# A change to a kernel

A Trainium2 kernel in raw Bass. Each change is traced through the code before it is run; then its result is given, and at the end why.

## The inputs

From the reference program:

~~~python
D_MODEL = 1024
BATCH = 1
SEQ = 512
DEPTH = 2
N_EVEN = (DEPTH + 1) // 2
N_ODD = DEPTH // 2
MEM_LEN = 256
NORM_EPS = 1e-6
MLA_HEADS = 8
MLA_NOPE = 64
MLA_ROPE = 32
MLA_QK = MLA_NOPE + MLA_ROPE
MLA_V = 64
MLA_Q_RANK = 384
MLA_KV_RANK = 256
ROPE_BASE = 10000.0
Q_BLOCK = 128
RW_HEADS = 8
RW_HEAD = 64
RW_DIM = RW_HEADS * RW_HEAD
RW_DECAY_LORA = 64
RW_AAA_LORA = 64
RW_GATE_LORA = 128
RW_LN_EPS = 64e-5
MLA_IN = MLA_Q_RANK + MLA_KV_RANK + MLA_ROPE
RW_IN = 3 * RW_DIM + RW_DECAY_LORA + RW_AAA_LORA + RW_GATE_LORA
EVEN_IN = MLA_IN + RW_IN
EVEN_MIX = MLA_HEADS * MLA_V + RW_DIM
SSM_INNER = 2 * D_MODEL
SSM_HEAD = 64
SSM_HEADS = SSM_INNER // SSM_HEAD
SSM_GROUPS = 4
SSM_STATE = 128
SSM_CONV = 4
SSM_CHUNK = 256
SSM_CONV_DIM = SSM_INNER + 2 * SSM_GROUPS * SSM_STATE
ODD_IN = SSM_INNER + SSM_CONV_DIM + SSM_HEADS
X_HEADS = 4
X_HEAD = 128
X_DIM = X_HEADS * X_HEAD
FFN_HIDDEN = -((-8 * D_MODEL) // (3 * 256)) * 256
CHUNK = 64
HEAD_DIM = 64
H_SPARSE = 8
def setup_inputs(seed=0):
    out = dict(first_inputs(seed))
    for name, value in second_inputs(seed + 1).items():
        if name != "x":
            out[name + "_2"] = value
    return out
def setup_inputs(seed=0):
    import zlib
    import numpy as np
    out = dict(_drawn_inputs(seed))
    spreads = {}
    factors = {'mla_q_norm': 6.497,
     'mla_kv_norm': 4.877,
     'mla_q_hnorm': 6.539,
     'mla_k_hnorm': 7.034,
     'rw_a0': 2.773,
     'rw_ln_b': 4.328,
     'ssm_conv_b': 2.854,
     'xa_norm_x': 6.011,
     'xa_norm_mem': 4.43,
     'xa_q_hnorm': 6.008,
     'xa_k_hnorm': 6.376,
     'mod_b_2': 4.435,
     'norm1_g_2': 7.006,
     'norm2_g_2': 5.481,
     'forget_bias_2': 2.905,
     'conv_b_2': 8.0,
     'final_g_2': 2.729}
    for name, (base, spread) in spreads.items():
        noise = np.random.default_rng([zlib.crc32(name.encode()), seed]).standard_normal(out[name].shape)
        drawn = base * np.exp(spread * noise) if base else spread * noise
        out[name] = jnp.asarray(drawn.astype(out[name].dtype))
    for name, factor in factors.items():
        out[name] = (out[name] * factor).astype(out[name].dtype)
    return out
~~~

## The kernel

This version passes the check below. Parts that the changes do not touch are left out, as marked.

~~~python
from contextlib import ExitStack
import numpy as np
import concourse.bass as bass
from concourse import mybir
F32 = mybir.dt.float32
F32R = mybir.dt.float32r
I32 = mybir.dt.int32
ALU = mybir.AluOpType
ACT = mybir.ActivationFunctionType
AX = mybir.AxisListType.X
ds = bass.ds
P = 128
S = 512
ST = S // P
# ... lines 15 to 90 left out
        self.PS = ctx.enter_context(nc.psum_tensor("banks", [P, 8, 512], F32))
# ... lines 92 to 96 left out
        self.H = self.view(A_H, 8, 512)
# ... lines 98 to 181 left out
class Opened:
# ... lines 183 to 193 left out
    def scalar(self, act):
        for s in range(self.N):
# ... lines 196 to 198 left out
            act.activation(self.weights(s, 0), self.source(s), ACT.Copy).then_inc(self.rounded, 1)
    def pool(self, pool):
        for s in range(self.N):
            pool.wait_ge(self.rounded, s + 1)
            pool.tensor_tensor(self.weights(s, 1), self.source(s), self.weights(s, 0), ALU.subtract).then_inc(
                self.k.slices_split, 1)
class Stream:
# ... lines 206 to 210 left out
        for job, finish, hi, lo in jobs:
# ... lines 212 to 224 left out
    def bank(self, q, j):
        job, c = self.chunks[q][:2]
        if job.tokens:
            return self.k.PS[:, q % 2 * 4 + j, 0:job.widths[c]]
        return self.k.PS[0:min(P, job.widths[c] - j * P), q % 2 * 4 + j, :]
# ... lines 230 to 249 left out
        for s, (q, job, c, t, finish, hi, lo) in enumerate(self.slices):
# ... lines 251 to 278 left out
    def round_slice(self, act, s):
# ... lines 280 to 285 left out
        act.activation(self.weights(s, 0), self.source(s), ACT.Copy).then_inc(self.rounded, 1)
    def rest_of_slice(self, pool, s):
        pool.wait_ge(self.rounded, s - self.opened + 1)
        pool.tensor_tensor(self.weights(s, 1), self.source(s), self.weights(s, 0), ALU.subtract).then_inc(
# ... lines 290 to 364 left out
    flush, rate, after = None, 2, None
# ... lines 366 to 388 left out
    def __init__(self, dst, after=None, flush=None, side=None, beside=None):
        self.dst, self.after, self.flush, self.side, self.beside = dst, after, flush, side, beside
# ... lines 391 to 411 left out
class Halves:
    def __init__(self, T, src, hi, lo, after=None):
        self.T, self.src, self.hi, self.lo, self.after = T, src, hi, lo, after
# ... lines 415 to 418 left out
    def scalar(self, act, q, c):
        for t in range(self.T):
            act.activation(self.hi(t), self.src(t), ACT.Copy).then_inc(self.rounded, 1)
            yield
    def vector(self, dve, link, q, c):
        for t in range(self.T):
            dve.wait_ge(self.rounded, t + 1)
            dve.tensor_tensor(self.lo(t), self.src(t), self.hi(t), ALU.subtract).then_inc(self.halved, 1)
# ... lines 427 to 433 left out
class Rms:
    def __init__(self, k, T, src, gain, halves, squares_at, n_squares, rows_at, tmp, n_tmp, dim, shift=None):
        self.k, self.T, self.src, self.gain, self.shift, self.turn = k, T, src, gain, shift, 0
        self.split = halves is not None
# ... lines 438 to 480 left out
        self.bank = bank
# ... lines 482 to 486 left out
    def spread_roots(self, pe, bank):
        self.rows = bank
        pe.wait_ge(self.inverted, self.turn + 1)
        for i in range(ST):
            m = pe.matmul(bank[:, i * P:(i + 1) * P], self.root[:, i:i + 1].to_broadcast([P, P]), self.k.ident, start=True,
# ... lines 492 to 496 left out
    def round(self, act, t):
        act.wait_ge(self.scaled, self.tiles(t + 1))
        src = self.tmp(t % self.n_tmp)
        if self.shift is None:
            ins = act.activation(self.hi(t), src, ACT.Copy)
# ... lines 502 to 504 left out
    def rest(self, dve, t):
        dve.wait_ge(self.rounded, self.tiles(t + 1))
        src = self.tmp(t % self.n_tmp)
        if self.shift is None:
            ins = dve.tensor_tensor(self.lo(t), src, self.hi(t), ALU.subtract)
        else:
            ins = dve.scalar_tensor_tensor(out=self.lo(t), in0=src, scalar=self.shift(t), in1=self.hi(t), op0=ALU.add,
                                           op1=ALU.subtract)
# ... lines 513 to 545 left out
class RowsLater(Rms):
    BESIDE = 3
    def __init__(self, k, T, src, gain, halves, squares_at, n_squares, rest_at, tmp, n_tmp, dim, heads_dim):
        super().__init__(k, T, src, gain, halves, squares_at, n_squares, rest_at, tmp, n_tmp, dim)
# ... lines 550 to 586 left out
class AddToX(Finish):
# ... lines 588 to 593 left out
        self.k, self.rms, self.gate, self.after, self.flush, self.rms_later = k, rms, gate, after, flush, rms_later
# ... lines 595 to 639 left out
    def vector(self, dve, link, q, c):
        for j in range(self.job.tiles(c)):
            self.stream.await_tile(dve, q, j)
            x, bank = self.k.X[:, self.first(c) + j, :], self.stream.bank(q, j)
            if self.gate is None:
# ... lines 645 to 658 left out
class Rider:
# ... lines 660 to 706 left out
    def multiply(self, pe, i, bank):
        pe.wait_ge(self.summed, i + 1)
        for j in range(4):
            m = pe.transpose(bank[:, j * P:(j + 1) * P], self.sum[:, j * P:(j + 1) * P], self.k.ident)
# ... lines 711 to 713 left out
class Gates(Finish):
# ... lines 715 to 717 left out
    def of(self, stream, job):
        super().of(stream, job)
# ... lines 720 to 742 left out
class Forget:
# ... lines 744 to 749 left out
    def signals(self, st):
        self.step, self.ready, self.bent, self.summed, self.staged, self.turned, self.rounded, self.done = st.signals(8)
# ... lines 752 to 767 left out
    def vector(self, dve, _link, q, c):
# ... lines 769 to 776 left out
        dve.tensor_tensor(self.a, self.a, self.b, ALU.subtract).then_inc(self.ready, 1)
        link.mark(dve.memset(self.sums, 0.0))
        dve.tensor_tensor(self.pick, self.k.ident[:, 0:8], self.k.ident[:, self.LOW:self.LOW + 8], ALU.add)
# ... lines 780 to 787 left out
    def turn(self, pe, bank):
        self.turn_bank = bank
        pe.wait_ge(self.staged, 1)
        for t in range(ST):
            m = pe.transpose(self.turn_bank[:, t * P:(t + 1) * P], self.sums[:, t, :], self.k.ident)
        m.then_inc(self.turned, 1)
    def round(self, act):
        act.wait_ge(self.turned, 1)
        act.activation(self.rows, self.turn_bank, ACT.Copy).then_inc(self.rounded, 1)
    def rest(self, dve):
        dve.wait_ge(self.rounded, 1)
        low = slice(self.LOW, self.LOW + 8)
        dve.tensor_tensor(self.rows[low, :], self.turn_bank[low, :], self.rows[low, :], ALU.subtract).then_inc(self.done, 1)
    def more(self, block):
        pass
class Head:
    def __init__(self, q, k, v, mask, keys, forget=None, number=0):
# ... lines 805 to 811 stand in the diff
        self.dk, self.dv, self.key_tiles, self.masked = dk, dv, key_tiles, masked
        self.per, self.units, self.all_keys = P // dv, len(heads) * ST, key_tiles(ST - 1)
        n, take = self.all_keys * P, Region(k, work_at)
        self.qT, self.kT = [take(S) for _ in range(2)], [take(n) for _ in range(2)]
        self.prob, self.probT = ([take(n) for _ in range(2)] for _ in range(2))
        self.sm = [take(n) for _ in range(2)] if masked else None
        self.out_tiles = [take(ST, P) for _ in range(2)]
        self.top, self.total, self.inv = take(8), take(8), take(8)
        self.end = take.at
    def signals(self, st):
        (self.q_turned, self.q_ready, self.k_turned, self.k_ready, self.scored, self.peaked, self.exped, self.p_turned,
         self.p_taken, self.mixed, self.out_done, self.o_turned, self.o_rounded, self.o_ready, self.step) = st.signals(15)
# ... lines 824 to 834 left out
    def new_keys(self, h):
        return h == 0 or self.heads[h].keys != self.heads[h - 1].keys
    def bank(self, n):
        return self.k.PS[:, n, :]
    def turned_o(self, u):
        h, t = divmod(u, ST)
        return h // self.per - 1 if t == 2 and h % self.per == 0 and h >= self.per else None
    def turn_q(self, pe, h):
        if h >= 1:
            pe.wait_ge(self.q_ready, h)
        for t in range(ST):
            m = pe.transpose(self.bank(self.QB)[0:self.dk, t * P:(t + 1) * P], self.heads[h].q[:, t, :], self.k.ident)
        m.then_inc(self.q_turned, 1)
# ... lines 848 to 855 stand in the diff
            m = pe.transpose(self.bank(self.KB)[0:self.dk, t * P:(t + 1) * P], self.heads[h].k[:, t, :], self.k.ident)
        m.then_inc(self.k_turned, 1)
    def await_scores_bank(self, pe, u):
        if u >= 2 and self.masked:
            pe.wait_ge(self.peaked, u - 1)
        elif u >= 2:
            pe.wait_ge(self.exped, u - 1)
    def scores(self, pe, u):
        h, t = divmod(u, ST)
        n, keys = self.keys(u), self.heads[h].keys
        if t == 0:
            pe.wait_ge(self.q_ready, h + 1)
            pe.wait_ge(self.k_ready, keys + 1)
        self.await_scores_bank(pe, u)
        pe.matmul(self.bank(self.SB[u % 2])[:, 0:n], self.qT[h % 2][0:self.dk, t * P:(t + 1) * P],
                  self.kT[keys % 2][0:self.dk, 0:n], start=True, stop=True).then_inc(self.scored, 1)
    def turn_p(self, pe, u):
# ... lines 873 to 875 left out
        for c in range(self.keys(u) // P):
            m = pe.transpose(self.bank(self.TB[u % 2])[:, c * P:(c + 1) * P], self.prob[u % 2][:, c * P:(c + 1) * P],
                             self.k.ident)
        m.then_inc(self.p_turned, 1)
    def mix(self, pe, u):
        h, t = divmod(u, ST)
        n = self.keys(u) // P
        pe.wait_ge(self.p_taken, u + 1)
        if u >= 2:
# ... lines 885 to 897 stand in the diff
        self.turn_k(pe, 0)
    def first_scores(self, pe):
        self.scores(pe, 0)
        self.scores(pe, 1)
    def tensor(self, pe):
        self.k.keep_busy(pe, self.SB[0], self.idle_first)
# ... lines 904 to 907 left out
    def go_on(self, pe):
        H = len(self.heads)
        for u in range(self.units):
            h, t = divmod(u, ST)
            if t == 0 and h + 1 < H:
                self.turn_q(pe, h + 1)
                if self.new_keys(h + 1):
                    self.turn_k(pe, h + 1)
            if u + 2 < self.units:
                self.scores(pe, u + 2)
            self.turn_p(pe, u)
            if u >= 1:
# ... lines 920 to 927 stand in the diff
        self.k.keep_busy(pe, self.TB[0], 6)
    def take_q(self, act, h):
        act.wait_ge(self.q_turned, h + 1)
        if h >= 2:
            act.wait_ge(self.scored, (h - 1) * ST)
        act.activation(self.qT[h % 2][0:self.dk, :], self.bank(self.QB)[0:self.dk, :], ACT.Copy,
                       scale=-self.scale).then_inc(self.q_ready, 1)
    def take_k(self, act, h):
        n, keys = self.all_keys * P, self.heads[h].keys
# ... lines 937 to 939 left out
        act.activation(self.kT[keys % 2][0:self.dk, :], self.bank(self.KB)[0:self.dk, 0:n],
                       ACT.Copy).then_inc(self.k_ready, 1)
    def exps(self, act, u):
# ... lines 943 to 946 left out
        src = self.sm[u % 2] if self.masked else self.bank(self.SB[u % 2])
        act.activation(self.prob[u % 2][:, 0:n], src[:, 0:n], ACT.Exp, bias=self.top[:, u % 8:u % 8 + 1],
                       scale=-1.0, accum_out=self.total[:, u % 8:u % 8 + 1]).then_inc(self.exped, 1)
    def take_p(self, act, u):
        n = self.keys(u)
        act.wait_ge(self.p_turned, u + 1)
        if u >= 2:
            act.wait_ge(self.mixed, u - 1)
# ... lines 955 to 961 stand in the diff
    def scalar(self, act, q, c):
        self.begin_scalar(act)
        self.go_on_scalar(act)
        yield
    def go_on_scalar(self, act):
        H = len(self.heads)
        self.exps(act, 0)
        for u in range(self.units):
            h, t = divmod(u, ST)
            if u + 1 < self.units:
                self.exps(act, u + 1)
            if t == 0 and h + 1 < H:
                self.take_q(act, h + 1)
                if self.new_keys(h + 1):
                    self.take_k(act, h + 1)
            self.take_p(act, u)
            if self.turned_o(u - 1) is not None:
                self.round_o(act, self.turned_o(u - 1))
        if self.opens:
            self.opens.scalar(act)
        self.round_o(act, H // self.per - 1)
    def rest_q(self, dve, h):
        pass
    def rest_k(self, dve, h):
        pass
    def peak(self, dve, u):
        n, top = self.keys(u), self.top[:, u % 8:u % 8 + 1]
# ... lines 989 to 991 left out
        scores = self.bank(self.SB[u % 2])[:, 0:n]
# ... lines 993 to 998 left out
    def invert(self, dve, link, u):
        dve.wait_ge(self.exped, u + 1)
        link.mark(dve.reciprocal(self.inv[:, u % 8:u % 8 + 1], self.total[:, u % 8:u % 8 + 1]))
    def out(self, dve, link, u):
        h, t = divmod(u, ST)
        p, part = divmod(h, self.per)
        if t == 0 and part == 0 and p >= 2:
            dve.wait_ge(self.o_turned, p - 1)
# ... lines 1007 to 1017 stand in the diff
        self.rest_k(dve, 0)
        self.peak(dve, 0)
        self.peak(dve, 1)
        self.go_on_vector(dve, link)
        yield
    def go_on_vector(self, dve, link):
        H = len(self.heads)
        for u in range(self.units):
            h, t = divmod(u, ST)
            if u >= 1:
                self.invert(dve, link, u - 1)
            if u + 2 < self.units:
                self.peak(dve, u + 2)
            if u >= 1:
# ... lines 1032 to 1039 stand in the diff
        self.out(dve, link, self.units - 1)
        self.rest_o(dve, H // self.per - 1)
class StackedHeads(Attend):
    ASIDE = 16
    def __init__(self, k, heads, scale, split_at, work_at, few_at, out_tiles, twice, hi, lo, aside):
        self.k, self.heads, self.scale, self.hi, self.lo, self.aside = k, heads, scale, hi, lo, aside
        self.dk = self.dv = HD
        self.key_tiles, self.masked, self.per = (lambda t: t + 1), True, 2
# ... lines 1048 to 1051 left out
        self.sm, self.prob, self.probT = ([take(S) for _ in range(2)] for _ in range(3))
        few = Region(k, few_at)
        self.top, self.total, self.inv = few(8), few(8), few(8)
        self.out_tiles, (self.q_twice, self.k_twice) = out_tiles, twice
    def signals(self, st):
        super().signals(st)
# ... lines 1058 to 1073 left out
    def pool(self, pool):
        for h in range(1, len(self.heads)):
            self.stage_q(pool, h)
            if self.new_keys(h):
                self.stage_k(pool, h)
    def turn_q(self, pe, h):
        if h >= 1:
# ... lines 1081 to 1101 stand in the diff
        if t == 0:
            pe.wait_ge(self.q_ready, h + 1)
            pe.wait_ge(self.k_ready, head.keys + 1)
            if head.forget:
                pe.wait_ge(head.forget.done, 1)
        self.await_scores_bank(pe, u)
        bank, q = self.bank(self.SB[u % 2])[:, 0:n], slice(t * P, (t + 1) * P)
# ... lines 1109 to 1122 left out
    def take_q(self, act, h):
# ... lines 1124 to 1126 left out
        act.activation(self.qs[h % 2], self.bank(self.QB), ACT.Copy, scale=-self.scale).then_inc(self.q_rounded, 1)
        if h * ST == self.ASIDE + ST:
            self.aside.round(act)
    def take_k(self, act, h):
        keys = self.heads[h].keys
# ... lines 1132 to 1134 left out
        act.activation(self.kh[keys % 2], self.bank(self.KB), ACT.Copy).then_inc(self.k_rounded, 1)
    def rest_q(self, dve, h):
        dve.wait_ge(self.q_rounded, h + 1)
        low = slice(HD, P)
        dve.scalar_tensor_tensor(out=self.qs[h % 2][low, :], in0=self.bank(self.QB)[low, :], scalar=-self.scale,
                                 in1=self.qs[h % 2][low, :], op0=ALU.mult, op1=ALU.subtract).then_inc(self.q_ready, 1)
        if h * ST == self.ASIDE + ST:
            self.aside.rest(dve)
    def rest_k(self, dve, h):
        keys = self.heads[h].keys
        dve.wait_ge(self.k_rounded, keys + 1)
        dve.tensor_tensor(self.kl[keys % 2], self.bank(self.KB), self.kh[keys % 2], ALU.subtract).then_inc(self.k_ready, 1)
class Gated(Finish):
    def __init__(self, k, hid_hi, hid_lo, sg_at, rider, rider0, after=None, flush=None):
        self.k, self.hi, self.lo, self.after, self.flush = k, hid_hi, hid_lo, after, flush
# ... lines 1150 to 1174 left out
    def scalar(self, act, q, c):
# ... lines 1176 to 1182 left out
        for p in range(2):
            act.wait_ge(self.made, 2 * c + p + 1)
            act.activation(self.hi(2 * c + p), self.slot(c, p), ACT.Copy).then_inc(self.rounded, 1)
        yield
        yield from self.rider.scalar(act, self.rider0 + c, self.rider0 + c == 11)
    def vector(self, dve, link, q, c):
# ... lines 1189 to 1197 left out
        for p in range(2):
            dve.wait_ge(self.rounded, 2 * c + p + 1)
            dve.tensor_tensor(self.lo(2 * c + p), self.slot(c, p), self.hi(2 * c + p), ALU.subtract).then_inc(self.halved, 1)
        yield
        yield from self.rider.vector(dve, link, self.rider0 + c, self.k.PS[:, q % 2 * 4, :])
class Convolved(Finish):
    def __init__(self, k, l, tile0, hid_hi, hid_lo, cv_at, sg_at, after=None, flush=None):
        self.k, self.l, self.tile0, self.hi, self.lo, self.after, self.flush = k, l, tile0, hid_hi, hid_lo, after, flush
# ... lines 1206 to 1216 left out
    def scalar(self, act, q, c):
# ... lines 1218 to 1233 left out
        for p in range(2):
            act.wait_ge(self.made, 2 * c + p + 1)
            act.activation(self.hi(2 * c + p), self.cv[:, p, :], ACT.Copy).then_inc(self.rounded, 1)
# ... lines 1237 to 1242 left out
    def vector(self, dve, link, q, c):
# ... lines 1244 to 1262 left out
        for p in range(2):
            dve.wait_ge(self.rounded, 2 * c + p + 1)
            dve.tensor_tensor(self.lo(2 * c + p), self.cv[:, p, :], self.hi(2 * c + p), ALU.subtract).then_inc(self.halved, 1)
        yield
class Mixed(Finish):
    def __init__(self, k, xbc, sg_at, after=None, flush=None, tile0=0, before=None):
        self.tile0, self.before = tile0, before
        self.k, self.xbc, self.sg, self.after, self.flush = k, xbc, k.view(sg_at, 4, S), after, flush
# ... lines 1271 to 1324 left out
    def __init__(self, k, y, sg_at, norms, after=None, flush=None):
        self.k, self.y, self.sg, self.norms, self.after, self.flush = k, y, k.view(sg_at, 4, S), norms, after, flush
# ... lines 1327 to 1385 left out
    def __init__(self, G, after=None, flush=None):
        self.G, self.after, self.flush = G, after, flush
# ... lines 1388 to 1398 left out
class MixBranches(Finish):
    def __init__(self, G, first, hi, lo, after=None, flush=None):
        self.G, self.first, self.hi, self.lo, self.after, self.flush = G, first, hi, lo, after, flush
# ... lines 1402 to 1409 left out
    def scalar(self, act, q, c):
# ... lines 1411 to 1413 left out
        for j in range(4):
            n = 4 * c + j
            act.wait_ge(self.made, n + 1)
            act.activation(self.hi(n), self.G[:, n, :], ACT.Copy).then_inc(self.rounded, 1)
            if j % 2:
                yield
    def vector(self, dve, link, q, c):
# ... lines 1421 to 1434 left out
        for j in range(4):
            n = 4 * c + j
            dve.wait_ge(self.rounded, n + 1)
            dve.tensor_tensor(self.lo(n), self.G[:, n, :], self.hi(n), ALU.subtract).then_inc(self.halved, 1)
            if j % 2:
                yield
def inverse_root(dve, link, v, r, t, done=None):
    link(dve.reciprocal(r, r))
    refine_root(dve, link, v, r, t, done)
def refine_root(dve, link, v, r, t, done=None):
# ... lines 1445 to 1447 left out
    if done is None:
        link(ins)
    else:
        ins.then_inc(done, 1)
def norm(k, src, T, group, dst, sq, n_sq, ones, dim, eps=EPS, width=S, gain=None, shift=None, r=None, eps_op=ALU.add):
    assert shift is None
# ... lines 1454 to 1457 left out
    with k.stage() as st:
        squared, summed, mean_ready, root_ready, sq_free, step, rr, done = st.signals(8)
# ... lines 1460 to 1463 left out
        def apply(dve, link, g):
            dve.wait_ge(root_ready, g + 1)
            inverse_root(dve, link, mean(g % 2), r(g % 2), r(2)[:, 0:width])
            for t in range(g * group, (g + 1) * group):
                if dst(t) is not src(t):
# ... lines 1469 to 1474 left out
                ins.then_inc(done, 1)
# ... lines 1476 to 1494 left out
        def _(dve):
            link = Link(dve, step)
            for g in range(G):
                dve.wait_ge(sq_free, (g + 1) * group)
                if g >= 2:
                    dve.wait_ge(done, (g - 1) * group)
# ... lines 1501 to 1504 left out
def setup(k):
    nc, dram, PS = k.nc, k.dram, k.PS
    k.ident, k.ones = k.const(P), k.const(P)
# ... lines 1508 to 1560 left out
    with k.stage() as st:
# ... lines 1562 to 1567 left out
        for name, ap, n in rows:
            done = 0
            while done < n:
                m = min(n - done, P - at_row % P)
                ROWS.append((at_row // P, at_row % P, m, ap[done:done + m, :]))
                at_row, done = at_row + m, done + m
# ... lines 1574 to 1640 left out
        def _(pe):
# ... lines 1642 to 1653 left out
            for t in range(n_tiles):
                pe.wait_ge(taken, n - 3)
                pe.transpose(PS[:, n % 4, 0:P], staging[:, t, :], k.ident).then_inc(turned, 1)
# ... lines 1657 to 1659 left out
            pe.transpose(PS[:, n % 4, 0:P], picks, k.ident).then_inc(turned, 1)
# ... lines 1661 to 1665 left out
        def _(dve):
# ... lines 1667 to 1676 left out
            for n, (theta, half) in enumerate(((10000.0, ROPE // 2), (500000.0, 8))):
# ... lines 1678 to 1681 left out
                inv = np.float32(theta) ** (-np.arange(half, dtype=np.float32) / np.float32(half))
# ... lines 1683 to 1765 left out
class MemHalves:
    IDLE = 6
    def __init__(self, k, l, later, at, hi, lo):
        self.k, self.l, self.hi, self.lo = k, l, hi, lo
# ... lines 1770 to 1775 left out
    def scalar(self, act, q, c):
        for _ in range(self.idle):
            yield
        for t in range(DT):
            act.wait_ge(self.scaled, t + 1)
            act.activation(self.hi(t), self.tmp[:, t % 3, :], ACT.Copy).then_inc(self.rounded, 1)
            yield
    def vector(self, dve, link, q, c):
        for _ in range(self.idle):
            yield
        for t in range(DT + 1):
# ... lines 1787 to 1791 left out
            if t >= 1:
                dve.wait_ge(self.rounded, t)
                dve.tensor_tensor(self.lo(t - 1), self.tmp[:, (t - 1) % 3, :], self.hi(t - 1),
                                  ALU.subtract).then_inc(self.halved, 1)
# ... lines 1796 to 1863 left out
class CrossAttend(Attend):
# ... lines 1865 to 1892 left out
    def take_q(self, act, h):
# ... lines 1894 to 1896 left out
        act.activation(self.qT[h % 2][0:self.dk, :], self.bank(self.QB)[0:self.dk, :], ACT.Copy).then_inc(self.q_ready, 1)
# ... lines 1898 to 1907 left out
    def peak(self, dve, u):
# ... lines 1909 to 1912 left out
        dve.tensor_reduce(raw, self.bank(self.SB[u % 2])[:, 0:n], AX, ALU.max).then_inc(self.low, 1)
# ... lines 1914 to 1936 left out
    heads = [Head(q[:, :, n * X_HD:(n + 1) * X_HD], kv[:, :, n * X_HD:(n + 1) * X_HD],
                  lambda c, n=n: kv[:, c, 512 + n * X_HD:512 + (n + 1) * X_HD], None, n) for n in range(X_H)]
# ... lines 1939 to 1971 left out
    hi, lo = k.split_view(hi_at, n, S), k.split_view(lo_at, n, S)
# ... lines 1973 to 2022 left out
    hi = lambda t: k.split_view(W(c_hi[t]), 1, S)[:, 0, :]
    lo = lambda t: k.split_view(W(c_lo[t]), 1, S)[:, 0, :]
# ... lines 2025 to 2034 left out
    keys = KeysValues(kk, v, squares, kv_norm)
    shifted = Shifted(k, p, [[4, 5, 6, 7], [12, 13]], bend=True)
    prep = HeadPrep(k, q, kk, squares, memory, latents, queries, keys, k.view(W(38), 4 * S), W(44) + ST * ROPE)
    heads = [Head(q[:, :, n * QK:(n + 1) * QK], kk[:, :, n * QK:(n + 1) * QK],
                  lambda t, n=n: v[:, t, n * V_MLA:(n + 1) * V_MLA], lambda t: k.causal[:, S - (t + 1) * P:S], n)
             for n in range(H_MLA)]
# ... lines 2041 to 2062 left out
class Latents(Finish):
    def __init__(self, k, c, rope, k_rope, after, q_norm, kv_norm, memory):
        self.k, self.c, self.rope, self.k_rope, self.after, self.memory = k, c, rope, k_rope, after, memory
# ... lines 2066 to 2098 left out
    def scalar(self, act, q, c):
# ... lines 2100 to 2106 left out
        if c == 0:
            self.stream.await_tile(act, q, 3)
            act.activation(self.rope, self.stream.bank(q, 3)[0:ROPE, :], ACT.Copy).then_inc(self.rope_taken, 1)
# ... lines 2110 to 2126 left out
        self.q, self.squares, self.latents, self.after = q, squares, latents, after
# ... lines 2128 to 2145 left out
class KeysValues(Finish):
    def __init__(self, kk, v, squares, after):
        self.kk, self.squares, self.after = kk, squares, after
        self.heads = kk.rearrange("p t (h d) -> p t h d", d=QK)
# ... lines 2150 to 2154 left out
    def scalar(self, act, q, c):
        heads = slice(4 * c, 4 * c + 4)
        for t in range(ST):
# ... lines 2158 to 2160 left out
            act.activation(self.v[:, t, heads, :], bank[:, :, NOPE:], ACT.Copy).then_inc(self.taken, 1)
# ... lines 2162 to 2171 left out
class MemNorm:
# ... lines 2173 to 2224 left out
    def vector(self, dve, link):
# ... lines 2226 to 2232 left out
        for m in range(MT):
            dve.tensor_scalar(self.diagonal[:, m, :], k.ident, self.root[:, m:m + 1], None, ALU.mult).then_inc(self.laid, 1)
# ... lines 2235 to 2247 left out
        self.k, self.squares, self.latents, self.queries, self.keys, self.tmp = k, squares, latents, queries, keys, tmp
        keys.prep = self
        n = ST * H_MLA
        self.heads = [a.rearrange("p t (h d) -> p t h d", d=QK) for a in (q, kk)]
# ... lines 2252 to 2342 left out
class RwkvPrep:
# ... lines 2344 to 2469 left out
    def vector(self, dve, link, _q, _c):
# ... lines 2471 to 2477 left out
        for t in range(RT):
            dve.wait_ge(self.taken, t + 1)
            dve.tensor_tensor_scan(self.c[:, t, :], self.mixes[0], self.lw[:, t, :], 0.0, ALU.mult, ALU.add).then_inc(self.scanned, 1)
            if t >= 1:
                dve.wait_ge(self.scanned, t)
                dve.tensor_tensor(self.lw[:, t - 1, :], self.c[:, t - 1, :], self.lw[:, t - 1, :],
                                  ALU.subtract).then_inc(self.less, 1)
# ... lines 2485 to 2487 left out
        dve.tensor_tensor(self.lw[:, RT - 1, :], self.c[:, RT - 1, :], self.lw[:, RT - 1, :], ALU.subtract).then_inc(self.less, 1)
# ... lines 2489 to 2533 left out
class RwkvOut:
    def __init__(self, k, y, v, bonus, g, hi, lo):
        W = at_tile
        self.k, self.y, self.v, self.bonus, self.g, self.hi, self.lo = k, y, v, bonus, g, hi, lo
# ... lines 2538 to 2546 left out
    def bank(self, t):
        return self.k.PS[:, (5, 6, 7, 4)[t], :]
# ... lines 2549 to 2576 left out
    def scalar(self, act, q, c):
# ... lines 2578 to 2587 left out
        for t in range(RT):
            act.wait_ge(self.ready, t + 1)
            act.activation(self.hi(t), self.y[:, t, :], ACT.Copy).then_inc(self.rounded, 1)
            yield
    def vector(self, dve, link, q, c):
# ... lines 2593 to 2610 left out
        def rest(t):
            dve.wait_ge(self.rounded, t + 1)
            dve.tensor_tensor(self.lo(t), y[:, t, :], self.hi(t), ALU.subtract).then_inc(self.halved, 1)
# ... lines 2614 to 2624 left out
def recurrence(k, ka, kb, kk, kr, kv, lam, y, places, both):
# ... lines 2626 to 2700 left out
    with k.stage() as st:
# ... lines 2702 to 2704 left out
        def clear(eng, v):
            eng.wait_ge(cleared, [i for i, z in enumerate(zeros_pool) if z is v][0] + 1)
# ... lines 2707 to 2888 left out
        def _(act):
            order = []
            def bank(i):
                return PS[:, i, :].rearrange("p (q n) -> p q n", n=P)
            def copy(c, name, dst, at, n):
                need(act, c, made_list, made, name)
                order.append((name, c))
                act.activation(dst, bank(at)[:, :, 0:n], ACT.Copy).then_inc(copied, 1)
            def spread(c, n, x):
# ... lines 2898 to 2903 left out
                act.activation(PAIR[x][:, :, FIRST], out[:, :, FIRST], ACT.Copy).then_inc(copied, 1)
# ... lines 2905 to 2907 left out
                act.activation(AT[x][i][LAST, :, LAST], out[LAST, :, FIRST], ACT.Copy).then_inc(copied, 1)
# ... lines 2909 to 2940 left out
            def bank(i, n=P):
                return PS[:, i, :].rearrange("p (q n) -> p q n", n=P)[:, :, 0:n]
# ... lines 2943 to 3081 left out
class Steps(Finish):
    def __init__(self, k, dt, tmp, cum, spread, rest_at, rounded_at, after=None, flush=None):
        self.k, self.after, self.flush, self.spread_with = k, after, flush, spread
# ... lines 3085 to 3096 left out
    def vector(self, dve, link, q, c):
# ... lines 3098 to 3115 left out
        mask, parts, ident, picks = self.spread_with
# ... lines 3117 to 3145 left out
    his, lo = [k.split_view(at, 8, S) for at in (A_H, W(40))], k.split_view(A_WORK, INNER // P, S)
# ... lines 3147 to 3154 left out
def state_space(k):
# ... lines 3156 to 3171 left out
    mask, parts, ident, picks = odd_spread(k)
# ... lines 3173 to 3177 left out
    with k.stage() as st:
# ... lines 3179 to 3217 left out
        def _(pe):
# ... lines 3219 to 3248 left out
            def spread_sums(n):
# ... lines 3250 to 3252 left out
                pe.matmul(PS[:, n % 2, :], ident, mask.rearrange("p t n -> p (t n)"), start=False, stop=True).then_inc(spread, 1)
# ... lines 3254 to 3282 left out
        def _(act):
            def aux(kind, g, c, n, i):
                bank = PS[:, AUX[n % 3], :]
                if kind == "B":
# ... lines 3287 to 3289 left out
                    act.activation(b_tok.rearrange("p t n -> p (t n)"), bank[:, 0:3 * P], ACT.Copy).then_inc(b_taken, 1)
                elif kind == "CB":
# ... lines 3292 to 3294 left out
                    act.activation(cb[g % 2], bank, ACT.Copy).then_inc(cb_taken, 1)
                elif kind == "ST" and c == 0:
                    act.wait_ge(grown, i)
                    if g >= 1:
                        act.wait_ge(mixed_in, 4 * g)
                        act.wait_ge(passed, 2 * g)
                    act.activation(state[:, 0, :], bank, ACT.Copy).then_inc(stated, 1)
                elif kind == "SP":
# ... lines 3303 to 3305 left out
                    act.activation(between[:, c, :], bank[:, 0:3 * P], ACT.Copy).then_inc(factored, 1)
# ... lines 3307 to 3316 left out
            def lay_pairs(g):
# ... lines 3318 to 3320 left out
                act.activation(pairs[g % 2], ones, ACT.Copy).then_inc(paired, 1)
# ... lines 3322 to 3359 left out
        def _(dve):
            link = Link(dve, step)
            def aux(kind, g, c, n, i):
# ... lines 3363 to 3370 left out
                elif kind == "ST" and c > 0:
                    dve.wait_ge(grown, i)
                    dve.wait_ge(passed, 2 * g + c)
                    if g >= 1:
                        dve.wait_ge(mixed_in, 4 * g)
                    dve.tensor_tensor(state[:, c, :], bank, (faded, mid)[c - 1], ALU.add).then_inc(stated, 1)
                elif kind == "IN":
                    dve.wait_ge(factored, i)
                    dve.wait_ge(mixed_in, i)
# ... lines 3380 to 3414 left out
            dve.tensor_tensor(fade, end[:, 0:64], end[:, 32:96], ALU.subtract).then_inc(prepared, 1)
            starts = cum[0:SSM_H, P - 1:S - 1].rearrange("p (t n) -> p t n", n=P)[:, :, 0:1]
            dve.tensor_tensor(since.rearrange("p (t n) -> p t n", n=P), cum[0:SSM_H, P:S].rearrange("p (t n) -> p t n", n=P),
                              starts.to_broadcast([SSM_H, 3, P]), ALU.subtract).then_inc(prepared, 1)
# ... lines 3419 to 3480 left out
        for first, heads in self.DONE.get(c, ()):
# ... lines 3482 to 3501 left out
    heads = [Head(cols(n * HD), cols(OFF_KA), lambda t: cols(OFF_VA)[:, t, :], lambda t: keep[:, t, 0:(t + 1) * P], 0)
             for n in range(8)]
# ... lines 3504 to 3529 left out
class IndexScores:
# ... lines 3531 to 3536 left out
        self.k, self.T, self.score, self.keys, self.gains_of = k, T, score, keys, gains_of
# ... lines 3538 to 3545 left out
    def bank(self, n):
        return self.k.PS[:, self.BANK[n % len(self.BANK)], :]
# ... lines 3548 to 3579 left out
    def take_q(self, act, i):
        act.wait_ge(self.turned, i + 2)
        act.activation(self.qT[i], self.bank(i), ACT.Copy).then_inc(self.q_up, 1)
# ... lines 3583 to 3686 left out
class Out:
# ... lines 3688 to 3698 left out
    def bank(self, f):
        return self.k.PS[:, (self.add.stream.first_chunk(self.add.job) + 1) % 2 * 4 + f % 3, :]
# ... lines 3701 to 3708 left out
    def scalar(self, act, q, c):
        for f in range(DT):
            act.wait_ge(self.turned, f + 1)
            act.activation(self.y[:, :, f * P:(f + 1) * P], self.bank(f).rearrange("p (t n) -> p t n", n=P),
                           ACT.Copy).then_inc(self.taken, 1)
# ... lines 3714 to 3734 left out
~~~

## The check

Each version is built for the chip and then run in the instruction-level simulator with its race detector on. The run must end, and the outputs must be finite and agree with the reference within bounds. A version can fail by a data race, a semaphore race, a deadlock, NaN or inf, wrong values, a read of memory that it has not written, or a refusal by the build. The simulator fills memory that was never written with NaN and refuses most reads of bytes that still belong to an earlier tile.

## Change 1, to the kernel above

~~~diff
--- before.py
+++ after.py
@@ -805,7 +805,7 @@
         self.q, self.k, self.v, self.mask, self.keys, self.forget, self.number = q, k, v, mask, keys, forget, number
 class Attend:
     opens = None
-    QB, KB, SB, TB, OB = 2, 3, (6, 7), (0, 1), (4, 5)
+    QB, KB, SB, TB, OB, OT = 2, 3, (6, 7), (0, 1), 4, 5
     def __init__(self, k, heads, scale, work_at, hi, lo, dk, dv, key_tiles, ready, masked=False, idle_first=0):
         self.idle_first = idle_first
         self.k, self.heads, self.scale, self.hi, self.lo, self.ready = k, heads, scale, hi, lo, ready
@@ -848,8 +848,6 @@
     def await_keys_bank(self, pe, h):
         if self.heads[h].keys >= 1:
             pe.wait_ge(self.k_ready, self.heads[h].keys)
-        if h >= 2 + self.per:
-            pe.wait_ge(self.o_ready, (h - 2) // self.per)
     def turn_k(self, pe, h):
         self.await_keys_bank(pe, h)
         for t in range(self.all_keys):
@@ -885,13 +883,17 @@
             pe.wait_ge(self.out_done, u - 1)
         for c in range(n):
             v = self.heads[h].v(c).unsqueeze(1).to_broadcast([P, self.per, self.dv])
-            m = pe.matmul(self.bank(self.OB[u % 2])[:, 0:P], self.probT[u % 2][:, c * P:(c + 1) * P], v, start=c == 0,
+            m = pe.matmul(self.mixed_in(u), self.probT[u % 2][:, c * P:(c + 1) * P], v, start=c == 0,
                           stop=c == n - 1)
         m.then_inc(self.mixed, 1)
+    def mixed_in(self, u):
+        return self.bank(self.OB)[:, u % 2 * P:(u % 2 + 1) * P]
     def turn_o(self, pe, p):
         pe.wait_ge(self.out_done, (p + 1) * self.per * ST)
+        if p >= 1:
+            pe.wait_ge(self.o_ready, p)
         for t in range(ST):
-            m = pe.transpose(self.bank(self.KB)[:, t * P:(t + 1) * P], self.out_tiles[p % 2][:, t, :], self.k.ident)
+            m = pe.transpose(self.bank(self.OT)[:, t * P:(t + 1) * P], self.out_tiles[p % 2][:, t, :], self.k.ident)
         m.then_inc(self.o_turned, 1)
     def begin(self, pe):
         self.turn_q(pe, 0)
@@ -920,8 +922,6 @@
                 self.mix(pe, u - 1)
             p = self.turned_o(u)
             if p is not None:
-                if h + 1 < H:
-                    pe.wait_ge(self.k_ready, self.heads[h + 1].keys + 1)
                 self.turn_o(pe, p)
         self.mix(pe, self.units - 1)
         self.turn_o(pe, H // self.per - 1)
@@ -955,7 +955,7 @@
         act.activation(self.probT[u % 2][:, 0:n], self.bank(self.TB[u % 2])[:, 0:n], ACT.Copy).then_inc(self.p_taken, 1)
     def round_o(self, act, p):
         act.wait_ge(self.o_turned, p + 1)
-        act.activation(self.hi(p), self.bank(self.KB), ACT.Copy).then_inc(self.o_rounded, 1)
+        act.activation(self.hi(p), self.bank(self.OT), ACT.Copy).then_inc(self.o_rounded, 1)
     def begin_scalar(self, act):
         self.take_q(act, 0)
         self.take_k(act, 0)
@@ -1007,11 +1007,11 @@
         dve.wait_ge(self.mixed, u + 1)
         link.wait()
         dve.tensor_scalar(self.out_tiles[p % 2][:, t, part * self.dv:(part + 1) * self.dv],
-                          self.bank(self.OB[u % 2])[:, 0:self.dv], self.inv[:, u % 8:u % 8 + 1], None,
+                          self.mixed_in(u)[:, 0:self.dv], self.inv[:, u % 8:u % 8 + 1], None,
                           ALU.mult).then_inc(self.out_done, 1)
     def rest_o(self, dve, p):
         dve.wait_ge(self.o_rounded, p + 1)
-        dve.tensor_tensor(self.lo(p), self.bank(self.KB), self.hi(p), ALU.subtract).then_inc(self.o_ready, 1)
+        dve.tensor_tensor(self.lo(p), self.bank(self.OT), self.hi(p), ALU.subtract).then_inc(self.o_ready, 1)
     def vector(self, dve, _link, q, c):
         link = Link(dve, self.step)
         self.rest_q(dve, 0)
@@ -1032,8 +1032,8 @@
                 self.out(dve, link, u - 1)
             if t == 0 and h + 1 < H:
                 self.rest_q(dve, h + 1)
-                if self.new_keys(h + 1):
-                    self.rest_k(dve, h + 1)
+            if t == 1 and h + 1 < H and self.new_keys(h + 1):
+                self.rest_k(dve, h + 1)
             if self.turned_o(u - 1) is not None:
                 self.rest_o(dve, self.turned_o(u - 1))
         self.invert(dve, link, self.units - 1)
@@ -1081,21 +1081,18 @@
             pe.wait_ge(self.q_ready, h)
         pe.wait_ge(self.q_staged, h + 1)
         if h * ST == self.ASIDE + ST:
-            pe.wait_ge(self.o_ready, 1)
             self.aside.turn(pe, self.bank(self.KB))
         for t in range(ST):
             m = pe.transpose(self.bank(self.QB)[:, t * P:(t + 1) * P], self.q_twice[:, t, :], self.k.ident)
         m.then_inc(self.q_turned, 1)
     def turn_k(self, pe, h):
         self.await_keys_bank(pe, h)
+        if self.heads[h].keys == 1:
+            pe.wait_ge(self.aside.done, 1)
         pe.wait_ge(self.k_staged, self.heads[h].keys + 1)
         for t in range(ST):
             m = pe.transpose(self.bank(self.KB)[:, t * P:(t + 1) * P], self.k_twice[:, t, :], self.k.ident)
         m.then_inc(self.k_turned, 1)
-    def turn_o(self, pe, p):
-        if (p + 1) * self.per * ST == self.ASIDE:
-            pe.wait_ge(self.aside.done, 1)
-        super().turn_o(pe, p)
     def scores(self, pe, u):
         h, t = divmod(u, ST)
         head, n = self.heads[h], self.keys(u)
~~~

### Trace

1. The diff, hunk by hunk.
 - `OB, OT = 4, 5`: `OB` stops being the pair (4, 5). Mixed outputs get bank 4, turned outputs get bank 5.
 - `await_keys_bank`: the `o_ready` wait is removed before keys are turned into bank 3.
 - `mix`: the destination becomes `mixed_in(u)`, columns 0:128 of bank 4 for even u and 128:256 for odd u.
 - `turn_o`: the bank goes from 3 to 5, with a new wait `o_ready >= p` for p >= 1.
 - `go_on`: the `k_ready` wait before `turn_o` is removed.
 - `round_o`, `out`, `rest_o`: their reads follow to banks 5, 4 and 5.
 - `go_on_vector`: `rest_k(h + 1)` moves from t == 0 to t == 1.
 - `StackedHeads.turn_q`: the `o_ready >= 1` wait before the aside is removed.
 - `StackedHeads.turn_k`: gains `aside.done >= 1` when keys == 1. The `turn_o` override goes.

2. Operand legality and names. `mixed_in(u)` is [128, 128] fp32, 512 bytes, inside one 2 KiB bank for both halves. `out` reads `[:, 0:self.dv]` of that half, with dv 64 or 128, so it stays inside. Any use of `self.OB[...]` in the omitted lines would index an int; none is printed, and nothing rests on it.

3. Accumulation bits. With both halves in bank 4, does `start=c == 0` of unit u damage unit u-1? It clears the bits of the whole bank but leaves data alone. Unit u-1's group has issued its last matmul before unit u's first, and matmuls complete in program order. The two groups are never open together, so sums stay right.

4. Bank 5. `turn_o(0)` writes it with no `o_ready` wait, and no earlier `turn_o` result exists. `turn_o(1)` waits `o_ready >= 1`, incremented by `rest_o(0)`, which itself waited on `o_rounded >= 1`. Both the ScalarE and VectorE reads of bank 5 are therefore finished. The last call, p = H/per - 1, waits `o_ready >= p`; `rest_o(p-1)` is issued earlier in the VectorE loop, at t == 3 of the following pair's first head. This bank is ordered.

5. Bank 3 after the removed waits. Output transposes no longer use it, so the two removed waits there had only that bank to protect. Keys turned for index `keys` still wait `k_ready >= keys`. The aside with ASIDE = 16 runs at h = 5, in PE trip u = 16. Head 0's keys were already consumed, since `scores` waited `k_ready >= 1`. `rest_q(5)` is followed by `aside.rest`, which increments `done`; the next keys wait for it. The stacked head list is only partly printed, but its first eight heads all have keys 0, so the first key change cannot precede the aside at h = 5.

6. Does the moved `rest_k` deadlock? Take h = 0 with new keys for head 1. PE trip 0 issues `turn_q(1)`, `turn_k(1)`, `scores(2)`. PE trip 1 issues `scores(3)`, `turn_p(1)`, `mix(0)`. VectorE trip 1 does `invert(0)`, `peak(3)`, `out(0)`, `rest_k(1)`; these need `scores(3)` and `mix(0)`, both in PE trip 1. PE trip 2 issues `scores(4)`, which needs `k_ready` 2, by then produced. The cycle does not form. In the final head the `h + 1 < H` guard skips the call, matching the PE side.

7. Bank 4 between engines. May PE write one half while VectorE reads the other? `mix` waits only `self.out_done, u - 1` for u >= 2.
 - u = 1: no `out_done` wait. It writes columns 128:256 while `out(0)` may be reading columns 0:64.
 - u = 2: `out_done >= 1`, so `out(0)` is finished but `out(1)` need not be. It writes columns 0:128 beside a read of 128:192.
 - u = 15: `out_done >= 14`, so `out(13)` is finished while `out(14)` may be in flight.
 Before the change these were banks 4 and 5, and distance two was enough.

8. Does another wait order `out(u-1)` before `mix(u)`? `mix(u)` is issued in PE trip u+1, after `scores(u+3)` and `turn_p(u+1)`. In the masked form `scores(u+3)` waits `peaked >= u+2`, meaning `peak(u+1)` is finished. VectorE issues `peak(u+1)` in trip u-1, before `out(u-2)`, hence before `out(u-1)`. The wait `p_taken >= u+1` comes from ScalarE's `take_p(u)`, which depends on `p_turned` and `mixed >= u-1`, not on `out(u-1)`. The exponentials for u+1 depend on `peak(u+1)`, again too early. The unmasked form waits on `exped`, which passes no later VectorE work. At head boundaries `q_ready` can carry later VectorE progress in the stacked class, but only once per four units. Lines 873 to 875 and 943 to 946 are omitted; the printed chain supplies no order.

9. Is different columns of one bank enough? The Trainium skill's PSUM page says a TensorE write and a VectorE access to one bank and quadrant at once raise a collision even at disjoint columns, with wrong data for the reader. Both accesses here cover all 128 partitions, so all four quadrants coincide. Of the mixes, `out(u-1)` waits only for `mixed >= u`, so it and `mix(u)` are mutually unordered.

10. Ranking. Steps 3 to 6 leave no wrong sum, unread bank or cycle. The unordered pair of step 7 exists from units 0 and 1 onward in every attention stage, and is expected to be reported as a PSUM bank conflict. The remaining doubt is whether the detector compares whole banks or bytes, and whether an omitted wait closes the pair. Forecast: a data race on bank 4 between `mix(u)` and `out(u-1)`.

Verdict before the run: it fails with a data race (chance of passing: 27 in 100).

### Result

The version failed with a data race.

~~~text
PsumBankConflict: PSUM bank conflict (core 0): PE WRITE(banks) and the earlier DVE READ(banks) both use PSUM bank 4, partitions 0-31, and nothing orders them: the earlier instruction is DVE instruction #192 and engine PE is only synchronized with DVE instructions through #188.
Prior Instruction I-2410 : DVE TensorScalarPtr wait:S[stage1_signal57]>=1 out=[dt.float32@work_set+29696:[[31006, 128], [1, 64]]] in=[dt.float32@banks_set+2048:[[4096, 128], [1, 64]], dt.float32@work_set+30736:[[31006, 128], [1, 1]]] op0=AluOpType.mult reverse0=False op1=AluOpType.bypass reverse1=False apply_transpose=False is_tensor_scalar_addr=False is_scalar_tensor_tensor=False is_tensor_tensor_scan=False negate_second_output=False  update:S[stage1_signal53]++1
Current Instruction I-1222 :  PE Matmult wait:S[stage1_signal51]>=2 out=[dt.float32@banks_set+2176:[[4096, 128], [1, 128]]] in=[dt.float32@work_set+17408:[[31006, 128], [0, 2], [1, 64]], dt.float32@work_set+28160:[[31006, 128], [1, 128]]] start_tensor_calc=True stop_tensor_calc=False tile_size=(128, 128) tile_position=(0, 0) 
~~~

## Trying a fix

Step 7 found it. PE I-1222, waiting `signal51` (`p_taken`) >= 2, is `mix(1)` at 2176; DVE #192, I-2410, is `out(0)` at 2048, both in bank 4. PE knows DVE only through #188. `mix(u)` must wait for `out(u - 1)`, from unit 1.

~~~diff
--- before.py
+++ after.py
@@ -880,6 +880,6 @@
         n = self.keys(u) // P
         pe.wait_ge(self.p_taken, u + 1)
-        if u >= 2:
-            pe.wait_ge(self.out_done, u - 1)
+        if u >= 1:
+            pe.wait_ge(self.out_done, u)
         for c in range(n):
             v = self.heads[h].v(c).unsqueeze(1).to_broadcast([P, self.per, self.dv])
~~~

`out_done >= u` means that `out(u - 1)` has read bank 4 before `mix(u)` writes it; `mixed` already orders the other direction. VectorE issues `out(u - 1)` in trip u, and it needs `mix(u - 1)` and `scores(u + 2)` from PE trip u, while `mix(u)` stands in trip u + 1, so no cycle forms. The remaining risk is a conflict on bank 5 or bank 3, or a left-out use of `OB`. Chance of passing: 84 in 100.

The patched version passed the check.

The pass confirms that the longer wait orders the reported pair and brings no deadlock; the patched version was not run on a chip. It cures the fault: one shared bank needs exactly this order. It gives up the overlap of `mix(u)` with `out(u - 1)`, while both halves of bank 4 stay in use. The moves to bank 5 and of `rest_k` passed together.

## Why change 1 failed

The Trainium skill's PSUM page decides the case: a TensorE write and a VectorE read on one bank and quadrant at once raise `PSUM_COLLISION` even at disjoint columns, and mostly spoil the read. Before the change the same wait at distance two was enough, because `self.OB[u % 2]` gave neighbouring units different banks. A chip would be harmed whenever the two overlap; not run.

The trace in hindsight. The forecast was right. Steps 7 to 9 decided it, and the message settles step 10's doubt about banks or bytes. Step 8's "only once per four units" can be read as granting an order at head boundaries, but `q_ready` gives none there: `rest_q(h+1)` stands before `out(4h)`, so it does not order `out(4h)` before `mix(4h+1)`. At a key change the stacked `rest_k` at `t == 1` follows `out(4h)`, and `scores(4h+4)` waits for `k_ready` before `mix(4h+1)`, so that pair is ordered; in the base class `k_ready` comes from ScalarE's `take_k`, and no printed line ties it to `out(4h)`. Step 10's "in every attention stage" rests partly on left-out lines of the subclasses; the failing run shows one stage. Step 5 speaks of "the two removed waits", while the diff removes four waits around bank 3. Step 8 also left lines 873 to 875 and 943 to 946 open; the message shows that they did not order the reported pair.

To carry over. When two alternating PSUM buffers are packed into one bank on the same 32-partition quadrant, check that the writer waits for the other buffer's reader on another engine too, since a wait at distance two covers only the reader of its own columns.
